# A change to a kernel

A Trainium2 kernel in raw Bass. Each change is traced through the code before it is run; then its result is given, and at the end why.

## The inputs

From the reference program:

~~~python
D_MODEL = 1024
BATCH = 1
SEQ = 512
DEPTH = 1
N_HEADS_A = D_MODEL // 128
HEAD_DIM_A = 64
A_QK_WIDTH = N_HEADS_A * 2 * HEAD_DIM_A
A_V_WIDTH = N_HEADS_A * 2 * HEAD_DIM_A
N_HEADS_B = D_MODEL // 128
DK_B = 128
DV_B = 128
B_QK_WIDTH = N_HEADS_B * DK_B
B_V_WIDTH = N_HEADS_B * DV_B
CONV_B = 4
CHUNK_B = 64
N_BRANCH = 2
D_FF = ((8 * D_MODEL // 3 + 127) // 128) * 128
CONV_FF = 3
D_PLE = 256
N_BUCKETS = 32
MAX_DISTANCE = 128
Q_BLOCK = 128
EPS = 1e-6
NEG_INF = -1e30
SPLITS = (A_QK_WIDTH, A_QK_WIDTH, A_V_WIDTH, B_QK_WIDTH, B_QK_WIDTH, B_V_WIDTH, B_V_WIDTH, N_HEADS_B, N_HEADS_B, N_BRANCH * D_MODEL)
D_IN = sum(SPLITS)
kernel_name = "hybrid_diffattn_gdn_convffn_block"
_drawn_inputs = setup_inputs
def setup_inputs(seed: int = 0) -> dict:
    key = jax.random.key(seed)
    ks = jax.random.split(key, 26)
    f32 = jnp.float32
    nrm = lambda k, shape, s: jax.random.normal(k, shape, f32) * s
    gain = lambda k, shape: 1.0 + 0.02 * jax.random.normal(k, shape, f32)
    dt = jnp.exp(jax.random.uniform(ks[10], (DEPTH, N_HEADS_B), f32, math.log(1e-3), math.log(1e-1)))
    return {
        "x": nrm(ks[0], (BATCH, SEQ, D_MODEL), 1.0),
        "p": nrm(ks[1], (DEPTH, BATCH, SEQ, D_PLE), 1.0),
        "w_in": nrm(ks[2], (DEPTH, D_MODEL, D_IN), D_MODEL ** -0.5),
        "attn_norm": gain(ks[3], (DEPTH, D_MODEL)),
        "qnorm_a": gain(ks[4], (DEPTH, HEAD_DIM_A)),
        "knorm_a": gain(ks[5], (DEPTH, HEAD_DIM_A)),
        "lam_a": nrm(ks[6], (DEPTH, 4, HEAD_DIM_A), 0.1),
        "subln_a": gain(ks[7], (DEPTH, 2 * HEAD_DIM_A)),
        "rel_bias": nrm(ks[8], (N_BUCKETS, N_HEADS_A), 0.3),
        "conv_b": nrm(ks[9], (DEPTH, CONV_B, 2 * B_QK_WIDTH + B_V_WIDTH), CONV_B ** -0.5),
        "a_log_b": jnp.log(jax.random.uniform(ks[11], (DEPTH, N_HEADS_B), f32, 1.0, 16.0)),
        "dt_bias_b": dt + jnp.log(-jnp.expm1(-dt)),
        "onorm_b": gain(ks[12], (DEPTH, DV_B)),
        "w_br_a": nrm(ks[13], (DEPTH, A_V_WIDTH, D_MODEL), A_V_WIDTH ** -0.5),
        "w_br_b": nrm(ks[14], (DEPTH, B_V_WIDTH, D_MODEL), B_V_WIDTH ** -0.5),
        "w_out": nrm(ks[15], (DEPTH, D_MODEL, D_MODEL), D_MODEL ** -0.5),
        "ffn_norm": gain(ks[16], (DEPTH, D_MODEL)),
        "w_up": nrm(ks[17], (DEPTH, D_MODEL, 2 * D_FF), D_MODEL ** -0.5),
        "conv_ff": nrm(ks[18], (DEPTH, CONV_FF, 2 * D_FF), CONV_FF ** -0.5),
        "conv_ff_bias": nrm(ks[19], (DEPTH, 2 * D_FF), 0.01),
        "w_down": nrm(ks[20], (DEPTH, D_FF, D_MODEL), D_FF ** -0.5),
        "ple_norm": gain(ks[21], (DEPTH, D_MODEL)),
        "w_ple_gate": nrm(ks[22], (DEPTH, D_MODEL, D_MODEL), D_MODEL ** -0.5),
        "w_ple_proj": nrm(ks[23], (DEPTH, D_PLE, D_MODEL), D_PLE ** -0.5),
    }
def setup_inputs(seed=0):
    import zlib
    import numpy as np
    out = dict(_drawn_inputs(seed))
    spreads = {}
    factors = {'attn_norm': 3.555,
     'qnorm_a': 7.974,
     'knorm_a': 6.906,
     'subln_a': 52.531,
     'onorm_b': 42.52,
     'ffn_norm': 12.279,
     'conv_ff_bias': 24.311,
     'ple_norm': 200.0,
     'rel_bias': 4.738,
     'p': 8.0,
     'w_ple_gate': 8.0,
     'w_ple_proj': 8.0}
    for name, (base, spread) in spreads.items():
        noise = np.random.default_rng([zlib.crc32(name.encode()), seed]).standard_normal(out[name].shape)
        drawn = base * np.exp(spread * noise) if base else spread * noise
        out[name] = __import__('jax').numpy.asarray(drawn.astype(out[name].dtype))
    for name, factor in factors.items():
        out[name] = (out[name] * factor).astype(out[name].dtype)
    return out
~~~

## The kernel

This version passes the check below. Parts that the changes do not touch are left out, as marked.

~~~python
import math
from contextlib import ExitStack
import numpy as np
import concourse.bass as bass
from concourse import mybir
F32 = mybir.dt.float32
F32R = mybir.dt.float32r
ALU = mybir.AluOpType
ACT = mybir.ActivationFunctionType
AX_X = mybir.AxisListType.X
P = 128
T = 512
NT = T // P
D = 1024
KD = D // P
H = 8
# ... lines 17 to 25 stand in the diff
KP = PLE // P
PIECE = 2
EPS = 1e-6
NEG = -1e30
LAM_INIT = 0.8 - 0.6 * math.exp(0.0)
COLS = {"qa": 0, "ka": D, "va": 2 * D, "qb": 3 * D, "kb": 4 * D, "vb": 5 * D, "zb": 6 * D,
        "ba": 7 * D, "g0": 7 * D + 16, "g1": 8 * D + 16}
C_ID, C_FLIP, C_CUM, C_HALF, C_ONES, C_MASK, C_HOT = 0, 1, 2, 3, 4, 5, 6
CONST_COLS = C_HOT * P + 384
LINE = 384
PA_ATTN, PA_FFN, PA_PLE, PA_CONV, PA_QN, PA_KN, PA_SUB, PA_ON = 0, 8, 16, 24, 120, 121, 122, 123
PA_TAP = (128, 128 + 44, 256)
PA_FBIAS = 256 + 44
def constants():
    c = np.zeros((P, CONST_COLS), np.float32)
    j, i = np.meshgrid(np.arange(P), np.arange(P), indexing="ij")
# ... lines 42 to 65 left out
class Segment:
    def __init__(self, stream, turns, slots, banks):
        self.first, self.turns, self.slots, self.banks = stream.count, turns, slots, banks
# ... lines 69 to 74 left out
    def at(self, n, turn=0):
        turn, n = turn + n // len(self.slots), n % len(self.slots)
        s, b = self.slots[n], self.banks[n]
        return Chunk(turn * len(self.slots) + (self.first + n), s,
                     turn * self.slots.count(s) + (self.slot0.get(s, 0) + self.slots[:n].count(s) + 1),
                     b, turn * self.banks.count(b) + (self.bank0.get(b, 0) + self.banks[:n].count(b)))
FIRST = ("qa", "ka", "va")
TURN = ("qb", "vb", "qa", "ka", "va", "zb")
LATE = ("qb", "vb", "zb")
# ... lines 84 to 86 left out
class Stream:
    def __init__(self):
# ... lines 89 to 93 left out
        self.keys = heads(H)
        self.first = heads(len(FIRST))
        self.lead = heads(len(TURN))
        self.heads = [heads(len(TURN)) for _ in range(H - 2)]
        self.late = heads(len(LATE))
        slots, four = [(self.count + i) % 4 for i in range(4)], [0, 1, 2, 3]
        self.mix_a = Segment(self, KD // 2, slots, [2, 1, 3, 0])
# ... lines 101 to 111 left out
FFN_FIRST = (0, 8, 16)
FFN_ORDER = (("up", 0), ("up", 1), ("down", 0), ("up", 2), ("down", 1), ("down", 2))
FFN_HALF = (0, 1, 0)
def build(nc, x, p, w_in, attn_norm, qnorm_a, knorm_a, lam_a, subln_a, rel_bias, conv_b, a_log_b,
          dt_bias_b, onorm_b, w_br_a, w_br_b, w_out, ffn_norm, w_up, conv_ff, conv_ff_bias, w_down,
          ple_norm, w_ple_gate, w_ple_proj, consts, out):
    stream = Stream()
    ctx = ExitStack()
    with ctx:
# ... lines 121 to 123 left out
        def sem(name):
            if name not in sems:
                sems[name] = ctx.enter_context(nc.semaphore(name))
            return sems[name]
# ... lines 128 to 130 left out
        hn_hi = sb("hn_hi", [P, KD, T], F32R)
        hn_lo = sb("hn_lo", [P, KD, T], F32R)
# ... lines 133 to 151 left out
        o_a = sb("o_a", [P, H + 1, T])
# ... lines 153 to 161 left out
        first = ExitStack()
        x_tok = sb("x_tok", [P, NT, D], F32, first)
        lamr = sb("lamr", [P, 4, 64], F32, first)
        slope = sb("slope", [P, H, 256], F32, first)
        prow = sb("prow", [P, 3, P], F32, first)
        hot = sb("hot", [33, LINE], F32, first)
        tab = sb("tab", [33, H], F32, first)
        line = sb("line", [H, LINE], F32, first)
        lamp = sb("lamp", [P, 2, 64], F32, first)
        ba_sb = sb("ba_sb", [16, T], F32, first)
        cum_rows = sb("cum_rows", [NT * H, P], F32, first)
        junk = sb("junk", [P, D], F32, first)
        alog = sb("alog", [P, H], F32, first)
        dtb = sb("dtb", [P, H], F32, first)
        first.close()
# ... lines 177 to 206 left out
        oa_hi, oa_lo, ob_hi, ob_lo = (
            sb(n, [P, H, T], F32R, ws) for n in ("oa_hi", "oa_lo", "ob_hi", "ob_lo"))
# ... lines 209 to 213 left out
        late = ExitStack()
        fa_hi = sb("fa_hi", [P, 16, T], F32R, late)
        fa_lo = sb("fa_lo", [P, 16, T], F32R, late)
        sqn = [sb(f"sqn{n}", [P, T], F32, late) for n in range(2)]
        rs = sb("rs", [P, T], F32, late)
        late.close()
        late = ExitStack()
        y_tok = sb("y_tok", [P, NT, D], F32, late)
        yg = sb("yg", [P, T], F32, late)
        yT = [sb(f"yT{n}", [P, T], F32, late) for n in range(2)]
        late.close()
# ... lines 225 to 230 left out
        xf = o_a[:, 1:H + 1, :].rearrange("p h (t c) -> p (h t) c", c=P)
# ... lines 232 to 255 left out
        def _(sp):
            def load(c, w, col0, k=KD, row0=0):
# ... lines 258 to 261 left out
                elif c.number > 3:
# ... lines 263 to 272 left out
            load(stream.keys.at(0), w_in0, COLS["kb"])
# ... lines 274 to 276 left out
            for n in (1, 2):
                load(stream.keys.at(n), w_in0, COLS["kb"] + n * P)
# ... lines 279 to 283 left out
            for n in (3, 4):
                load(stream.keys.at(n), w_in0, COLS["kb"] + n * P)
# ... lines 286 to 303 left out
            for n in range(5, H):
                load(stream.keys.at(n), w_in0, COLS["kb"] + n * P)
                key_rows(n - 3)
            for n, name in enumerate(FIRST):
                load(stream.first.at(n), w_in0, COLS[name])
# ... lines 309 to 318 left out
            for n, name in enumerate(LATE):
                if n == 1:
                    rows_of(H - 1)
                load(stream.late.at(n), w_in0, COLS[name] + (H - 2 + AHEAD[name]) * P)
            for seg, gate, branch in ((stream.mix_a, COLS["g0"], bra0), (stream.mix_b, COLS["g1"], brb0)):
# ... lines 324 to 334 left out
            for name, part in FFN_ORDER:
                if name == "up":
                    with sp.Fori(0, FFN_PARTS[part] // 2) as n:
                        for q in range(4):
                            first = (FFN_FIRST[part] + q // 2) * P + (q % 2) * FF
                            load(stream.up[part].at(q, n), w_up0, n * (2 * P) + first)
                    if part == 0:
                        sp.wait_ge(product_ready, stream.up[0].first)
# ... lines 343 to 361 left out
        def _(pool):
# ... lines 363 to 380 left out
            pool.memset(o_a[:, 1:H + 1, :], 0.0).then_inc(sem("xf_set"), 1)
            for c in [stream.ba.at(0)] + [stream.keys.at(n) for n in range(H)]:
                both(c)
            for c in [stream.first.at(n) for n in range(len(FIRST))] + [stream.lead.at(n) for n in range(len(TURN))]:
# ... lines 385 to 394 left out
            for n in range(len(LATE)):
                both(stream.late.at(n))
            for n in range(13):
                both(stream.mix_a.at(n))
            for n in range(13, 16):
                split(stream.mix_a.at(n))
# ... lines 401 to 412 left out
        def _(pe):
            for name in ("a_turned", "a_scores"):
                pe.sem_inc(sem(name), 1)
            def gemm(c, x_hi, x_lo, k=KD, x0=0, more=None, ready=None):
                pe.wait_ge(low_ready, c.number + 1)
                if not isinstance(c.uses, int) or c.uses > 0:
                    pe.wait_ge(bank_free[c.bank], c.uses)
                acc = bank[c.bank][:, :]
                for i in range(k):
                    if ready is not None:
                        pe.wait_ge(sem(ready[0]), ready[1] + i + 1)
                    for n, (w, xx) in enumerate(((whi, x_hi), (whi, x_lo), (wlo, x_hi))):
                        last = i == k - 1 and n == 2
                        mm = pe.matmul(acc, w[c.slot][:, i, :], xx[:, x0 + i, :],
                                       start=(i == 0 and n == 0), stop=last)
                    if i < k - 1:
                        yield
                if more is not None:
                    mm = more(acc)
                mm.then_inc(product_ready, 1)
                yield
# ... lines 434 to 440 left out
                def step(self, n=1):
                    for _ in range(n):
                        while self.gens:
                            try:
                                next(self.gens[0])
                                break
                            except StopIteration:
                                self.gens.pop(0)
# ... lines 449 to 472 left out
            run(gemm(stream.ba.at(0), hn_hi, hn_lo, ready=("h_split", 0)))
            f = Fill(*[gemm(stream.keys.at(n), hn_hi, hn_lo) for n in range(H)],
                     *[gemm(stream.first.at(n), hn_hi, hn_lo) for n in range(len(FIRST))])
# ... lines 476 to 498 left out
            def key_products(h):
# ... lines 500 to 503 left out
                elif h < 3:
# ... lines 505 to 514 left out
            for h in range(H):
# ... lines 516 to 518 left out
                if h == H - 1:
                    qk_sum(0, 0, stream.first.at(0))
                f.step(3)
            f.step(3)
            qk_sum(0, 1, stream.first.at(1))
# ... lines 524 to 529 left out
            def scores(h, i):
                if i == 0:
                    pe.wait_ge(sem("qka_ready"), h * 2 + 3)
                    pe.wait_ge(sem("oa_done"), h + 1)
                else:
                    pe.wait_ge(sem("a_wT"), h * 4 + i)
                for j in range(2):
                    s = slice(64 * j, 64 * j + 64)
                    mm = pe.matmul(bank[3 + j][:, 0:(i + 1) * P], qa[s, i * P:(i + 1) * P],
                                   ka[s, 0:(i + 1) * P], start=True, stop=True)
                mm.then_inc(sem("a_scores"), 1)
            def turn_w(h, i):
                pe.wait_ge(sem("a_w"), h * 4 + (i + 1))
                for t in range(i + 1):
                    mm = pe.transpose(bank[3][:, t * P:(t + 1) * P], pr[0][:, t * P:(t + 1) * P], ident)
                mm.then_inc(sem("a_turned"), 1)
# ... lines 546 to 552 left out
            def k_turn(h):
                pe.wait_ge(sem("k_silu"), h + 1)
                if h > 0:
                    pe.wait_ge(sem("turned_read"), h)
                else:
                    pe.wait_ge(sem("lower"), H)
                for t in range(NT):
                    mm = pe.transpose(tiles(6)[:, t, :], key(h)[:, t * P:(t + 1) * P], ident)
                mm.then_inc(sem("kb_T"), 1)
# ... lines 562 to 603 left out
                b = (5, 7)[g % 2]
                pe.wait_ge(sem("placed"), 4)
                pe.wait_ge(sem("inverse_ui"), g + 3)
                for n in range(8):
                    m = g * 8 + n
                    mm = pe.matmul(bank[b][LOW, n * HEAD:(n + 1) * HEAD], lt6[UP, m, :], xf[UP, m, UP],
                                   start=True, stop=True)
                mm.then_inc(sem("inverse_x"), 1)
            def lead_turn(at, fill):
                f = Fill(*fill)
                scores(0, 0)
                f.step(7)
                turn_w(0, 0)
                f.step(1)
                scores(0, 1)
                f.step(8)
# ... lines 620 to 633 stand in the diff
                attend(0)
                f.step(2)
                attention_sum(0)
                qk_sum(1, 1, at("ka"))
                f.step(1)
                pair_low(0)
                pair_low(1)
                f.step(2)
                pair_high(0)
                pair_high(1)
                f.step(2)
                half_low(0)
                half_low(1)
                f.step(1)
                half_high(0)
                half_high(1)
# ... lines 650 to 656 left out
            def turn(h, at, fill, attention=True, more_a=True, steps=STEPS):
                a = h + 1
                f = Fill(*fill)
                before, scan = steps
                if attention:
                    scores(a, 0)
                f.step(before[0])
                pe.wait_ge(sem("q_silu"), h + 1)
                if h > 0:
                    pe.wait_ge(sem("ob_scaled"), h)
                    pe.wait_ge(sem("ob_sq"), h)
                else:
                    pe.wait_ge(sem("k_copied"), 1)
                for t in range(NT):
                    s = slice(t * P, (t + 1) * P)
                    mm = pe.matmul(tiles(6)[:, t, :], key(h)[:, s], qb[:, s], start=True, stop=True)
                mm.then_inc(sem("qk"), 1)
                if h > 0:
                    ob_sum(h - 1)
                f.step(before[1])
                if attention:
                    turn_w(a, 0)
# ... lines 679 to 713 stand in the diff
                for t in range(NT):
                    ts = slice(t * P, (t + 1) * P)
                    if t > 0:
                        pe.wait_ge(sem("state"), h * 3 + t)
                        pe.matmul(tiles(7)[:, t, :], key(h)[:, ts], state[:, :], start=True, stop=True).then_inc(sem("ks"), 1)
                        pe.matmul(bank[6][:, ts], state[:, :], qeg[:, t, :], start=True, stop=False, skip_group_check=True)
                        f.step(scan[t][2])
                        pe.wait_ge(sem("v_rest"), h * 3 + t)
                        pe.matmul(tiles(7)[:, t, :], xf[:, h * NT + t, :], vbt[:, t, :], start=True, stop=True).then_inc(sem("v_mm"), 1)
                    f.step(scan[t][0])
                    pe.wait_ge(sem("vnew"), h * NT + (t + 1))
                    if t == 0 and h > 0:
                        pe.wait_ge(sem("ob_sum_read"), h)
                    if t < NT - 1:
                        pe.matmul(bank[5][:, 0:P], kdec[:, t, :], us[:, t, :], start=True, stop=True).then_inc(sem("kv"), 1)
                    if t == 0 and attention:
                        pe.wait_ge(sem("k_copied"), a + 1)
                    mm = pe.matmul(bank[6][:, ts], us[:, t, :], at_[:, t, :], start=(t == 0), stop=True, skip_group_check=True)
                    if t == NT - 1:
                        mm.then_inc(sem("ob_mm"), 1)
                    f.step(scan[t][1])
                    if t == 0 and attention:
                        attend(a)
                    if t == 1 and more_a:
                        qk_sum(h + 2, 1, at("ka"))
                    if t == 2 and attention:
                        attention_sum(a)
                if attention:
                    f.rest()
                return f
            def fill_of(seg, names, h=0):
                return [gemm(seg.at(n, h), hn_hi, hn_lo) for n in range(len(names))]
            def place(seg, names, h=0):
                return lambda name: seg.at(names.index(name), h)
# ... lines 748 to 758 stand in the diff
            f = turn(H - 1, None, fill, attention=False, more_a=False, steps=STEPS_LAST)
            f.step(1)
            ob_sum(H - 1)
            f.rest()
            for q in range(2):
                run(gemm(stream.mix_a.at(2 + q, 2), oa_hi, oa_lo))
            def mix(seg, n, hi, lo, ready=None):
                for q in range(2):
                    run(gemm(seg.at(q, n), hn_hi, hn_lo))
                for q in range(2):
                    run(gemm(seg.at(2 + q, n), hi, lo, ready=ready if q == 0 else None))
            with pe.Fori(3, KD // 2) as n:
                mix(stream.mix_a, n, oa_hi, oa_lo)
            mix(stream.mix_b, 0, ob_hi, ob_lo, ready=("o_split", H))
            with pe.Fori(1, KD // 2) as n:
# ... lines 774 to 780 left out
            for n in range(KD):
# ... lines 782 to 786 left out
                run(gemm(stream.out.at(n % 4, n // 4), mx_hi, mx_lo, ready=("gb_used", 2) if n == 0 else None))
            def first_of(c, stage):
                f = Fill(gemm(c, hn_hi, hn_lo, ready=("n_split", stage * KD)))
# ... lines 790 to 792 left out
            for name, part in FFN_ORDER:
                first_k, k = 8 * FFN_HALF[part], FFN_PARTS[part]
                if name == "up":
                    if part == 0:
                        first_of(stream.up[0].at(0), 0)
                        for q in range(1, 4):
                            run(gemm(stream.up[0].at(q), hn_hi, hn_lo))
                    with pe.Fori(1 if part == 0 else 0, k // 2) as n:
                        for q in range(4):
                            run(gemm(stream.up[part].at(q, n), hn_hi, hn_lo))
# ... lines 803 to 808 left out
                else:
                    pe.wait_ge(sem("fa_lo"), FFN_FIRST[part] + k)
                    with pe.Fori(0, KD // 4) as n:
                        for q in range(4):
                            run(gemm(stream.down[part].at(q, n), fa_hi, fa_lo, k, first_k))
# ... lines 814 to 819 left out
            def ple(n, q):
                if isinstance(n, int) and n + q == 0:
                    first_of(stream.ple.at(0), 1)
                else:
                    run(gemm(stream.ple.at(2 * q, n), hn_hi, hn_lo))
                run(gemm(stream.ple.at(2 * q + 1, n), p_hi, p_lo, KP))
# ... lines 826 to 834 left out
        def _(act):
            act.sem_inc(sem("a_exp"), 1)
            def done(ins, name, value):
                ins.then_inc(sem(name) if isinstance(name, str) else name, 1)
                act.wait_ge(sem(name) if isinstance(name, str) else name, value)
# ... lines 840 to 846 left out
            def high(c):
# ... lines 848 to 850 left out
                done(nc.scalar.activation(whi[c.slot][:, :, :], raw[c.slot][:, :, :], ACT.Copy), high_ready, c.number + 1)
# ... lines 852 to 875 left out
            for c in range(KD):
                act.wait_ge(sem("x_T"), c + 1)
                done(nc.scalar.activation(hn_hi[:, c, :], bank[IN_BANKS[c % len(IN_BANKS)]][:, :], ACT.Copy,
                                          scale=pt[:, PA_ATTN + c:PA_ATTN + c + 1]), "h_high", c + 1)
            def prep_qk(h, n, c):
                dst = (qa_raw, ka_raw)[n]
                act.wait_ge(product_ready, c.number + 1)
                act.wait_ge(sem("qka_ready"), h * 2 + 1)
                done(nc.scalar.activation(dst[:, :], bank[c.bank][:, :], ACT.Copy), "qka_raw", h * 2 + (n + 1))
                done(nc.scalar.activation(sqr[n][:, :], dst[:, :], ACT.Square), "a_sq", h * 2 + (n + 1))
# ... lines 886 to 890 left out
            def prep_v(h, c):
                act.wait_ge(product_ready, c.number + 1)
                done(nc.scalar.activation(va_raw[:, :], bank[c.bank][:, :], ACT.Copy), bank_free[c.bank], c.uses + 1)
                act.sem_inc(sem("va_raw"), 1)
            def v_copy(h):
                act.wait_ge(sem("va_T"), h + 1)
                done(nc.scalar.activation(va[:, :], bank[4][:, :], ACT.Copy), "va_ready", h + 1)
# ... lines 898 to 915 left out
            def keep_w(h, i):
                act.wait_ge(sem("a_turned"), h * 4 + (i + 1) + 1)
                done(nc.scalar.activation(wT[:, 0:i + 1, i * P:(i + 1) * P], tiles(3)[:, 0:i + 1, :], ACT.Copy),
# ... lines 919 to 922 left out
            def first_tap(h, n, c):
                act.wait_ge(product_ready, c.number + 1)
                if h > 0:
                    if n == 0:
                        act.wait_ge(sem("qk"), h)
                        act.wait_ge(sem("qeg"), h)
                    if n == 2:
                        act.wait_ge(sem("vb_T"), h)
                done(nc.scalar.activation((qb, key(h), vb)[n][:, :], bank[c.bank][:, :], ACT.Copy,
                                          scale=col(PA_CONV + 72 + 8 * n, h)), f"tap{n}", h + 1)
# ... lines 933 to 946 left out
            def gate_z(h, c):
# ... lines 948 to 951 left out
                nc.scalar.activation(zb[:, :], bank[c.bank][:, :], ACT.Copy)
# ... lines 953 to 961 left out
            def k_copy(h):
# ... lines 963 to 965 left out
                done(nc.scalar.activation(kT[:, :, :], tiles(6), ACT.Copy), "k_copied", h + 1)
# ... lines 967 to 985 left out
            def key_decay(h):
                act.wait_ge(sem(f"key_rows{h % 2}"), 16 * (h // 2 + 1))
                if h > 1:
                    act.wait_ge(sem("lower"), h - 1)
                for t in range(NT):
                    ins = nc.scalar.activation(decs[h % 2][:, t, :], crows[h % 2][:, t, :], ACT.Relu,
                                               bias=gates[:, G_CUM, t, h:h + 1], scale=-1.0)
                done(ins, "key_rows_read", h + 1)
                done(nc.scalar.activation(decs[h % 2][:, :, :], decs[h % 2][:, :, :], ACT.Exp, scale=-1.0), "key_dec", h + 1)
            def diagonals(h):
                m = slice(h * NT, (h + 1) * NT)
                act.wait_ge(sem("lower"), h + 1)
                nc.scalar.activation(dd[strip(1), m, 0:SUB], dd[strip(1), m, SUB:2 * SUB], ACT.Copy)
                done(nc.scalar.activation(dd[strip(3), m, 0:SUB], dd[strip(3), m, SUB:2 * SUB], ACT.Copy), "diagonals", h + 1)
            def place_rows():
                act.wait_ge(sem("xf_set"), 1)
                act.wait_ge(sem("turned_back"), 1)
                for b in (1, 0):
                    done(nc.scalar.activation(xf[strip(b), :, HEAD + SUB * b:HEAD + SUB * (b + 1)], dd[strip(b), :, 0:SUB], ACT.Copy),
                         "placed", 2 - b)
            def place_columns():
                act.wait_ge(sem("turned_back"), 2)
                for b in (2, 3):
                    done(nc.scalar.activation(xf[strip(b), :, strip(b)], li[strip(b), :, :], ACT.Copy), "placed", b + 1)
# ... lines 1010 to 1015 left out
            def pair_copy(g):
# ... lines 1017 to 1019 left out
                nc.scalar.activation(dd[strip(1), m, 0:SUB], groups(b, SUB)[strip(1), :, :], ACT.Copy)
                done(nc.scalar.activation(dd[strip(3), m, 0:SUB], groups(b, SUB)[strip(3), :, :], ACT.Copy), "inverse_ui", g + 1)
            def half_copy(g):
                b = (5, 7)[g % 2]
                act.wait_ge(sem("inverse_u"), g + 3)
                done(nc.scalar.activation(lt6[UP, 8 * g:8 * g + 8, :], groups(b, HEAD)[UP, :, :], ACT.Copy), "inverse_ui", g + 3)
            def lead_turn(at):
                softmax(0, 0)
                keep_w(0, 0)
                first_tap(0, 0, at("qb"))
                softmax(0, 1)
                keep_w(0, 1)
                first_tap(0, 2, at("vb"))
# ... lines 1033 to 1037 left out
                prep_qk(1, 0, at("qa"))
                softmax(0, 3)
                silu_exp(0, 2)
                prep_r(1, 0, at("qa"))
                keep_w(0, 3)
                v_copy(0)
                prep_qk(1, 1, at("ka"))
                attention_square(0)
                square_q(0)
                place_rows()
                pair_copy(0)
                pair_copy(1)
                place_columns()
                attention_root(0)
                prep_r(1, 1, at("ka"))
                half_copy(0)
                half_copy(1)
                prep_v(1, at("va"))
# ... lines 1056 to 1067 stand in the diff
                    ob_r(h - 1)
                if attention:
                    keep_w(a, 0)
                gate_z(h, gate_at("zb"))
                if attention:
                    first_tap(a, 0, at("qb"))
                    softmax(a, 1)
                    keep_w(a, 1)
                    silu_exp(a, 0)
                    softmax(a, 2)
                    first_tap(a, 2, at("vb"))
                    head_exps(a)
                    keep_w(a, 2)
                    k_copy(a)
                    if more_a:
                        prep_qk(h + 2, 0, at("qa"))
                    square_q(a)
                    softmax(a, 3)
                    silu_exp(a, 2)
                    keep_w(a, 3)
                    v_copy(a)
# ... lines 1089 to 1097 stand in the diff
                if more_a:
                    prep_r(h + 2, 1, at("ka"))
                act.wait_ge(sem("ob_mm"), h + 1)
                if h > 0:
                    act.wait_ge(sem("ob_done"), h + 1)
                done(nc.scalar.activation(sqo[:, :], bank[6][:, :], ACT.Square), "ob_sq", h + 1)
                if more_a:
                    prep_v(h + 2, at("va"))
                if not attention:
                    gate_a(2)
                    gate_a(3)
            def gate_a(n):
                c, g = stream.mix_a.at(n % 2, n // 2), sqr[n % 2][:, :]
                act.wait_ge(product_ready, c.number + 1)
                if n >= 2:
                    act.wait_ge(sem("ga_used"), n - 1)
                done(nc.scalar.activation(g, bank[c.bank][:, :], ACT.Exp, scale=-1.0), bank_free[c.bank], c.uses + 1)
                link(nc.scalar.activation(g, g, ACT.Ln, bias=sm[:, 29:30]))
# ... lines 1116 to 1136 stand in the diff
            key_norms()
            prep_r(0, 1, stream.first.at(1))
            prep_v(0, stream.first.at(2))
            places = [place(stream.lead, TURN)] + [place(stream.heads[h], TURN) for h in range(H - 2)] + [place(stream.late, LATE)]
            lead_turn(places[0])
            for h in range(H - 2):
                turn(h, places[h + 1], places[h])
            turn(H - 2, places[H - 1], places[H - 2], more_a=False)
            turn(H - 1, None, places[H - 1], attention=False, more_a=False)
            ob_r(H - 1)
            def mix(seg, n, made, used, ahead, own=2):
                for q in range(2):
                    c = seg.at(q, n)
                    act.wait_ge(product_ready, c.number + 1)
                    act.wait_ge(sem(used), n * 2 + (q - 1 + ahead))
                    done(nc.scalar.activation(sg[q][:, :], bank[c.bank][:, :], ACT.Sigmoid), bank_free[c.bank], c.uses + 1)
# ... lines 1153 to 1160 left out
            mix(stream.mix_a, 2, "ga_made", "ga_used", 0, own=0)
            act.wait_ge(sem("ob_done"), H + 1)
            for k in range(H):
                done(nc.scalar.activation(ob_hi[:, k, :], o_b[:, k, :], ACT.Copy), "o_high", H + k + 1)
            with act.Fori(3, KD // 2) as n:
                mix(stream.mix_a, n, "ga_made", "ga_used", 0)
# ... lines 1167 to 1169 left out
            def split_x1(stage, n, gain):
                act.wait_ge(sem("x1_ready"), stage * KD + n + 1)
                done(nc.scalar.activation(hn_hi[:, n, :], x1[:, n, :], ACT.Copy, scale=pt[:, gain + n:gain + n + 1]),
# ... lines 1173 to 1186 left out
            for name, part in FFN_ORDER:
                if name == "up":
                    seg = stream.up[part]
                    for pair in range(FFN_PARTS[part]):
# ... lines 1191 to 1199 left out
                        done(nc.scalar.activation(fa_hi[:, 8 * FFN_HALF[part] + pair, :], tn[:, :], ACT.Copy),
                             "fa_hi", f + 1)
                    if part == 0:
                        for c in range(KP):
                            act.wait_ge(sem("p_T"), c + 1)
                            done(nc.scalar.activation(p_hi[:, c, :], bank[5 + c][:, :], ACT.Copy), "p_high", c + 1)
                elif part < 2:
# ... lines 1207 to 1227 left out
        def _(dve):
            for name in ("ob_done", "qka_ready", "oa_done", "yT"):
# ... lines 1230 to 1233 left out
            def done(ins, name, value):
                ins.then_inc(sem(name) if isinstance(name, str) else name, 1)
                dve.wait_ge(sem(name) if isinstance(name, str) else name, value)
# ... lines 1237 to 1265 left out
            for c in range(KD):
# ... lines 1267 to 1270 left out
                done(V.scalar_tensor_tensor(out=hn_lo[:, c, :], in0=bank[IN_BANKS[c % len(IN_BANKS)]][:, :],
                                            scalar=pt[:, PA_ATTN + c:PA_ATTN + c + 1],
                                            in1=hn_hi[:, c, :].bitcast(F32), op0=ALU.mult, op1=ALU.subtract),
# ... lines 1274 to 1392 left out
            def substitute(j0, j1):
                for j in range(j0, j1):
                    n, w = SUB - 1 - j, j + 1
                    part = prod[:, 0:n * w].rearrange("p (i c) -> p i c", c=w)
                    link(V.tensor_tensor(part, li[:, w:SUB, j:w].to_broadcast([P, n, w]),
                                         xs[:, j:w, 0:w].to_broadcast([P, n, w]), ALU.mult))
                    link(V.tensor_tensor(xs[:, w:SUB, 0:w], xs[:, w:SUB, 0:w], part, ALU.subtract))
# ... lines 1400 to 1406 left out
                dve.wait_ge(sem("inverse_x"), g + 1)
                V.tensor_scalar(xf[strip(0), m, SUB:2 * SUB], groups(b, SUB)[strip(0), :, :], -1.0, None, ALU.mult)
                link(V.tensor_scalar(xf[strip(2), m, 3 * SUB:P], groups(b, SUB)[strip(2), :, :], -1.0, None, ALU.mult))
                done(V.transpose(xf[strip(1), m, HEAD:HEAD + SUB], xf[strip(0), m, SUB:2 * SUB]), "pairs", g + 1)
            def half_take(g):
                b = (5, 7)[g % 2]
                dve.wait_ge(sem("inverse_x"), g + 3)
                done(V.tensor_scalar(xf[LOW, 8 * g:8 * g + 8, UP], groups(b, HEAD)[LOW, :, :], -1.0, None, ALU.mult),
                     "xf_ready", g + 1)
            def finish_ob(h):
                dve.wait_ge(sem("ob_r"), h + 1)
                done(V.tensor_tensor(dyn(o_b, h), dyn(o_b, h), sqo[:, :], ALU.mult), "ob_done", h + 2)
            def attention_scale(h):
                dve.wait_ge(sem("oa_r"), h + 1)
                done(V.scalar_tensor_tensor(out=dyn(o_a, h),
# ... lines 1422 to 1432 stand in the diff
                substitute(12, 14)
                combine(0, 1)
                steps(conv(0, 0, at("qb")))
                maxima(0, 2)
                substitute(14, 17)
                combine(0, 2)
                steps(conv(0, 2, at("vb")))
                maxima(0, 3)
                steps(finish_silu(0, 0))
                substitute(17, 19)
                combine(0, 3)
                substitute(19, 31)
                turn_back()
                steps(finish_silu(0, 2))
                decay(0)
                pair_take(0)
                pair_take(1)
                prep(1, 0)
                half_take(0)
                half_take(1)
                attention_scale(0)
                prep(1, 1)
                half_take(2)
                half_take(3)
            def turn(h, at, attention=True, more_a=True):
                a = h + 1
                if attention:
                    maxima(a, 0)
                dve.wait_ge(sem("qk"), h + 1)
                dve.wait_ge(sem("dec"), h + 1)
                done(V.tensor_tensor(flat(at_), bank[6][:, :], flat(dec), ALU.mult), "qk_read", h + 1)
                dve.wait_ge(sem("eg"), h + 1)
# ... lines 1465 to 1470 stand in the diff
                if attention:
                    if h > 0:
# ... lines 1473 to 1479 stand in the diff
                if attention:
                    combine(a, 1)
                    steps(conv(a, 0, at("qb")))
                    maxima(a, 2)
                    steps(finish_silu(a, 0))
                    combine(a, 2)
                    steps(conv(a, 2, at("vb")))
                    maxima(a, 3)
# ... lines 1488 to 1495 stand in the diff
                    side = finish_silu(a, 2) + [lambda: decay(a)]
                else:
                    side = [lambda: None] + [lambda q=q: mix_a(q, stream.mix_a.at(2 + q), sqr[q]) for q in range(2)]
                if more_a:
                    side.append(lambda: prep(h + 2, 0))
                dve.wait_ge(sem("v_mm"), h * NT + 1)
                done(V.tensor_copy(us[:, 0, :], tiles(7)[:, 0, :]), "vnew", h * NT + 1)
                for t in range(NT):
                    if t > 0:
                        dve.wait_ge(sem("ks"), h * 3 + t)
                        done(V.scalar_tensor_tensor(out=vbt[:, t, :], in0=tiles(7)[:, t, :],
                                                    scalar=gates[:, G_EXP, t, h:h + 1], in1=vbt[:, t, :],
                                                    op0=ALU.mult, op1=ALU.subtract), "v_rest", h * 3 + t)
                        dve.wait_ge(sem("v_mm"), h * NT + t + 1)
                        done(V.tensor_scalar(us[:, t, :], tiles(7)[:, t, :], -1.0, None, ALU.mult), "vnew", h * NT + t + 1)
                    if side:
                        side.pop(0)()
                    if t < NT - 1:
                        dve.wait_ge(sem("kv"), h * 3 + (t + 1))
                        if t == 0:
                            done(V.tensor_copy(state[:, :], bank[5][:, 0:P]), "state", h * 3 + 1)
                        else:
                            done(V.scalar_tensor_tensor(out=state[:, :], in0=state[:, :], scalar=egl[:, h % 2, t, :],
                                                        in1=bank[5][:, 0:P], op0=ALU.mult, op1=ALU.add),
                                 "state", h * 3 + (t + 1))
                if attention:
# ... lines 1522 to 1527 stand in the diff
                done(V.scalar_tensor_tensor(out=sqo[:, :], in0=sqb[h % 2][:, :], scalar=EPS * P * P, in1=sqo[:, :],
                                            op0=ALU.mult, op1=ALU.add), "ob_mixed", h + 1)
            def finish_z(h):
                dve.wait_ge(sem("z_sigmoid"), h + 1)
                done(V.tensor_tensor(zb[:, :], zb[:, :], silu[1][:, :], ALU.mult), "zb_ready", h + 1)
            def low_a(chunks):
                for k in chunks:
                    dve.wait_ge(sem("o_high"), k + 1)
                    done(V.tensor_tensor(oa_lo[:, k, :], o_a[:, k, :], oa_hi[:, k, :].bitcast(F32), ALU.subtract),
                         "o_split", k + 1)
            def mix_a(n, c, gate):
                dve.wait_ge(sem("ga_made"), n + 1)
                dve.wait_ge(product_ready, c.number + 1)
                done(V.tensor_tensor(dyn(o_a, n), gate[:, :], bank[c.bank][:, :], ALU.mult), bank_free[c.bank], c.uses + 1)
                dve.sem_inc(sem("ga_used"), 1)
            def place(seg, names, h=0):
                return lambda name: seg.at(names.index(name), h)
            dve.wait_ge(sem("cum_T"), 1)
            done(V.tensor_copy(cum_rows[:, :], bank[5][0:NT * H, P:2 * P]), "cum_turned", 1)
            for h in range(H):
                steps(conv(h, 1, stream.keys.at(h)))
# ... lines 1549 to 1560 left out
            lead_turn(place(stream.lead, TURN))
            for h in range(H - 2):
                turn(h, place(stream.heads[h], TURN))
            turn(H - 2, place(stream.late, LATE), more_a=False)
            turn(H - 1, None, attention=False, more_a=False)
            finish_ob(H - 1)
            mix_a(2, stream.mix_a.at(2, 1), sqr[0])
            mix_a(3, stream.mix_a.at(3, 1), sqr[1])
            def low_b(chunks):
                for k in chunks:
                    dve.wait_ge(sem("o_high"), H + k + 1)
                    done(V.tensor_tensor(ob_lo[:, k, :], o_b[:, k, :], ob_hi[:, k, :].bitcast(F32), ALU.subtract),
                         "o_split", H + k + 1)
            for k in range(4, KD):
                mix_a(k, stream.mix_a.at(2 + k % 2, k // 2), sg[k % 2])
                if k in (5, 6):
                    low_b(range(4 * k - 20, 4 * k - 16))
            def mix_b_turn(n):
                for q in range(2):
# ... lines 1580 to 1583 left out
                    link(V.tensor_tensor(sg[q][:, :], sg[q][:, :], dyn(o_a, k), ALU.add))
# ... lines 1585 to 1589 left out
            def low(stage, c, gain):
                dve.wait_ge(sem("n_high"), stage * KD + c + 1)
                done(V.scalar_tensor_tensor(out=hn_lo[:, c, :], in0=x1[:, c, :], scalar=pt[:, gain + c:gain + c + 1],
                                            in1=hn_hi[:, c, :].bitcast(F32), op0=ALU.mult, op1=ALU.subtract),
# ... lines 1594 to 1604 left out
            for n in range(KD):
                c = stream.out.at(n % 4, n // 4)
                dve.wait_ge(sem("x_turned"), n + 1)
                if n == 0:
                    dve.wait_ge(product_ready, stream.out.first)
# ... lines 1610 to 1644 left out
            for name, part in FFN_ORDER:
                if name == "up":
                    if part == 2:
                        dve.wait_ge(product_ready, stream.up[2].first)
# ... lines 1649 to 1716 left out
~~~

## The check

Each version is built for the chip and then run in the instruction-level simulator with its race detector on. The run must end, and the outputs must be finite and agree with the reference within bounds. A version can fail by a data race, a semaphore race, a deadlock, NaN or inf, wrong values, a read of memory that it has not written, or a refusal by the build. The simulator fills memory that was never written with NaN and refuses most reads of bytes that still belong to an earlier tile.

## Change 1, to the kernel above

~~~diff
--- before.py
+++ after.py
@@ -17,9 +17,9 @@
 HEAD = 64
 SUB = 32
 ROWS = 4 * H
-STEPS = ((2, 3, 1, 3, 5, 1, 3, 5, 1, 4, 5), ((1, 1), (1, 1, 1), (1, 1, 1), (1, 1, 1)))
-STEPS_LATE = ((2, 3, 1, 2, 4, 1, 2, 3, 1, 2, 2), ((0, 0), (1, 1, 1), (1, 1, 1), (1, 1, 1)))
-STEPS_LAST = ((2, 3, 2, 3, 4, 1, 3, 3, 1, 2, 1), ((1, 1), (2, 2, 2), (2, 2, 2), (2, 2, 2)))
+STEPS = ((2, 3, 1, 8, 1, 8, 1, 9), ((1, 1), (1, 1, 1), (1, 1, 1), (1, 1, 1)))
+STEPS_LATE = ((2, 3, 1, 7, 1, 8, 1, 8), ((0, 0), (1, 1, 1), (1, 1, 1), (1, 1, 1)))
+STEPS_LAST = ((2, 3, 2, 7, 1, 5, 1, 3), ((1, 1), (2, 2, 2), (2, 2, 2), (2, 2, 2)))
 FF = 2816
 KF = FF // P
 PLE = 256
@@ -620,14 +620,13 @@
                 turn_w(0, 1)
                 f.step(1)
                 scores(0, 2)
-                f.step(8)
+                f.step(9)
                 turn_w(0, 2)
                 f.step(1)
                 scores(0, 3)
                 k_turn(0)
-                f.step(4)
+                f.step(8)
                 qk_sum(1, 0, at("qa"))
-                f.step(4)
                 turn_w(0, 3)
                 v_turn(0)
                 f.step(2)
@@ -679,35 +678,31 @@
                 f.step(before[2])
                 if attention:
                     scores(a, 1)
-                f.step(before[3])
                 pe.wait_ge(sem("vb_ready"), h + 1)
                 pe.wait_ge(sem("qk_read"), h + 1)
                 for t in range(NT):
                     mm = pe.transpose(tiles(6)[:, t, :], vb[:, t * P:(t + 1) * P], ident)
                 mm.then_inc(sem("vb_T"), 1)
+                f.step(before[3])
+                if attention:
+                    turn_w(a, 1)
                 f.step(before[4])
                 if attention:
-                    turn_w(a, 1)
+                    scores(a, 2)
+                    k_turn(a)
                 f.step(before[5])
                 if attention:
-                    scores(a, 2)
+                    turn_w(a, 2)
                 f.step(before[6])
-                if attention:
-                    k_turn(a)
-                f.step(before[7])
-                if attention:
-                    turn_w(a, 2)
-                f.step(before[8])
                 if attention:
                     scores(a, 3)
                 pe.wait_ge(sem("xf_ready"), H // 2)
                 pe.wait_ge(sem("xf_set"), 3)
                 pe.wait_ge(sem("turned_read"), h + 1)
                 pe.matmul(tiles(7)[:, 0, :], xf[:, h * NT, :], vbt[:, 0, :], start=True, stop=True).then_inc(sem("v_mm"), 1)
-                f.step(before[9])
+                f.step(before[7])
                 if more_a:
                     qk_sum(h + 2, 0, at("qa"))
-                f.step(before[10])
                 if attention:
                     turn_w(a, 3)
                     v_turn(a)
@@ -748,11 +743,12 @@
             lead_turn(place(stream.lead, TURN), fill_of(stream.lead, TURN))
             for h in range(H - 2):
                 turn(h, place(stream.heads[h], TURN), fill_of(stream.heads[h], TURN))
-            turn(H - 2, place(stream.late, LATE), fill_of(stream.late, LATE) + [gemm(stream.mix_a.at(0, 0), hn_hi, hn_lo)],
+            turn(H - 2, place(stream.late, LATE), fill_of(stream.late, LATE) + [gemm(stream.mix_a.at(q, 0), hn_hi, hn_lo) for q in range(2)],
                  more_a=False, steps=STEPS_LATE)
             fill = []
             for n in range(2):
-                fill += [gemm(stream.mix_a.at(q, n), hn_hi, hn_lo) for q in range(1 - n, 2)]
+                if n > 0:
+                    fill += [gemm(stream.mix_a.at(q, n), hn_hi, hn_lo) for q in range(2)]
                 fill += [gemm(stream.mix_a.at(2 + q, n), oa_hi, oa_lo, ready=("o_split", 0) if n + q == 0 else None)
                          for q in range(2)]
             fill += [gemm(stream.mix_a.at(q, 2), hn_hi, hn_lo) for q in range(2)]
@@ -1056,12 +1052,14 @@
                 half_copy(2)
                 half_copy(3)
                 decay_exp(0)
+            def high_a(chunks):
+                for k in chunks:
+                    act.wait_ge(sem("oa_done"), k + 2)
+                    done(nc.scalar.activation(oa_hi[:, k, :], o_a[:, k, :], ACT.Copy), "o_high", k + 1)
             def turn(h, at, gate_at, attention=True, more_a=True):
                 a = h + 1
                 if not attention:
-                    act.wait_ge(sem("oa_done"), H + 1)
-                    for k in range(H):
-                        done(nc.scalar.activation(oa_hi[:, k, :], o_a[:, k, :], ACT.Copy), "o_high", k + 1)
+                    high_a(range(H - 1, H))
                 if attention:
                     softmax(a, 0)
                 if h > 0:
@@ -1089,9 +1087,15 @@
                     if more_a:
                         prep_r(h + 2, 0, at("qa"))
                         prep_qk(h + 2, 1, at("ka"))
+                    if not more_a:
+                        high_a(range(2))
                     attention_square(a)
                     decay_exp(a)
+                    if not more_a:
+                        high_a(range(2, 4))
                     attention_root(a)
+                    if not more_a:
+                        high_a(range(4, H - 1))
                 else:
                     gate_a(0)
                     gate_a(1)
@@ -1116,21 +1120,22 @@
                 done(nc.scalar.activation(g, g, ACT.Exp, scale=-1.0), "ga_made", n + 1)
             def place(seg, names, h=0):
                 return lambda name: seg.at(names.index(name), h)
+            first_tap(0, 1, stream.keys.at(0))
             for h in range(H):
-                first_tap(h, 1, stream.keys.at(h))
                 if h == 1:
                     act.wait_ge(sem("g_cum"), 1)
                     link(nc.scalar.activation(plane(G_EXP), plane(G_CUM), ACT.Exp))
                     act.wait_ge(sem("g_cum"), 2)
                     link(nc.scalar.activation(plane(G_KD), plane(G_T), ACT.Exp))
                 silu_exp(h, 1)
+                if h < H - 1:
+                    first_tap(h + 1, 1, stream.keys.at(h + 1))
                 if h > 1:
                     diagonals(h - 2)
-                if h > 0:
-                    key_decay(h - 1)
+                for k in ((), (0, 1))[h] if h < 2 else (h,):
+                    key_decay(k)
+            prep_qk(0, 0, stream.first.at(0))
             diagonals(H - 2)
-            key_decay(H - 1)
-            prep_qk(0, 0, stream.first.at(0))
             diagonals(H - 1)
             prep_r(0, 0, stream.first.at(0))
             prep_qk(0, 1, stream.first.at(1))
@@ -1422,11 +1427,11 @@
                                             in0=bank[3][:, :], scalar=gsub, in1=pr[1][:, :],
                                             op0=ALU.mult, op1=ALU.mult), "oa_done", h + 2)
             def lead_turn(at):
-                substitute(0, 4)
+                substitute(0, 2)
                 prep(0, 1)
-                substitute(4, 7)
+                substitute(2, 6)
                 maxima(0, 0)
-                substitute(7, 9)
+                substitute(6, 9)
                 combine(0, 0)
                 substitute(9, 12)
                 maxima(0, 1)
@@ -1465,6 +1470,8 @@
                 done(V.tensor_tensor(flat(qeg), qb[:, :], flat(eg), ALU.mult), "qeg", h + 1)
                 if attention:
                     combine(a, 0)
+                else:
+                    low_a(range(2, 4))
                 dve.wait_ge(sem("k_copied"), h + 1)
                 done(V.tensor_tensor(kdec[:, :, :], kT[:, :, :], gcols(G_KD, h).to_broadcast([P, NT, P]), ALU.mult),
                      "kb_read", h + 1)
@@ -1473,7 +1480,7 @@
                         finish_ob(h - 1)
                     maxima(a, 1)
                 else:
-                    low_a(range(6))
+                    low_a(range(4, 6))
                 dve.wait_ge(sem("vb_T"), h + 1)
                 done(V.tensor_tensor(vbt[:, :, :], tiles(6), kroot[:, h * NT:(h + 1) * NT].unsqueeze(2).to_broadcast([P, NT, P]),
                                      ALU.mult), "turned_read", h + 1)
@@ -1488,8 +1495,8 @@
                     finish_z(h)
                     combine(a, 3)
                 else:
+                    low_a(range(6, 8))
                     finish_ob(h - 1)
-                    low_a(range(6, 8))
                     finish_z(h)
                 side = []
                 if attention:
@@ -1522,6 +1529,8 @@
                     attention_scale(a)
                 if more_a:
                     prep(h + 2, 1)
+                elif attention:
+                    low_a(range(2))
                 dve.wait_ge(sem("ob_sq"), h + 1)
                 done(V.scalar_tensor_tensor(out=dyn(o_b, h), in0=bank[6][:, :], scalar=col(PA_ON), in1=zb[:, :],
                                             op0=ALU.mult, op1=ALU.mult), "ob_scaled", h + 1)
~~~

### Trace

1. Hunks in diff order.
- `STEPS`, `STEPS_LATE` and `STEPS_LAST` shrink from 11 to 8 entries of fill steps before the scan.
- PE `lead_turn`: steps 8→9 and 4→8, and the 4 after `qk_sum(1, 0)` goes.
- PE `turn`: vb transposes (bank 6, `vb_T`) move ahead of `before[3]`, and `k_turn(a)` joins `scores(a, 2)`.
- PE fills: `mix_a.at(1, 0)` moves from the last turn's fill into the late one.
- ACT: new `high_a` splits the `oa_hi` copies over two turns (`oa_done`, `o_high`).
- ACT key loop: `first_tap(h + 1, 1)`, `key_decay` and `prep_qk(0, 0)` come earlier.
- DVE: `substitute` ranges are recut, and `low_a` is split into 0–1, 2–3, 4–5 and 6–7 (`o_split`).

2. Step totals. Old `STEPS` sums to 2+3+1+3+5+1+3+5+1+4+5 = 33; new 2+3+1+8+1+8+1+9 = 33. Old late is 23, new 31, and the late fill grows from 32 to 40 steps (five gemms of 8). Late scan steps are 0+3+3+3 = 9, and 31+9 = 40, so the fill is used up. Last: 25 becomes 24, with one gemm fewer in the fill.

3. Order of `product_ready`. Old order is mix_a 0 | 1, 2, 3 | 0, 1, 2, 3 of the next trip. New is 0, 1 | 2, 3 | 0, 1, 2, 3. The chunk numbers rise in the same sequence, so no count is displaced.

4. Ordinary turn: does moving the vb transposes starve anyone? They wait `vb_ready` ≥ h+1 and `qk_read` ≥ h+1. DVE makes `qk_read` after `maxima(a, 0)`, and `scores(a, 0)` and the qk matmuls are already issued. `k_turn(a)` waits `turned_read` ≥ h+1. It follows `scores(a, 2)`, whose wait on `a_wT` needs `combine(a, 1)`, which DVE issues after `turned_read`. Both waits are met.

5. Does fill step 33, the first of `va`, now before `qk_sum(h + 2, 0)`, wait on a bank that `prep_r` frees? The bank list of `heads` is left out. If gemms rotate over three banks, `va` reuses the bank of `vb`, freed by `conv(a, 2)`, which does not need that sum. The printed lines do not settle this.

6. ACT key loop. `key_decay(h)` for h>1 waits `lower` ≥ h-1, the same value that `diagonals(h - 2)` just waited for. Heads 0 and 1 are taken at h=1, after `g_cum`. Heads 2 to 7 are taken once each, so `key_dec` counts stay 1..8. Whether PE reaches keys gemm 2 without `key_dec` of head 0 depends on omitted lines.

7. `substitute` covers 0–2, 2–6, 6–9, 9–12 and onward; every column is still taken once in order. `prep(0, 1)` only moves between two of them.

8. `high_a` in turn H-2 takes ranges 0–1, 2–3 and 4–6, waiting `oa_done` ≥ k+2, at most 8 for k=6. `attention_scale(6)` ran a turn earlier and gives 8. `high_a(range(7, 8))` in turn H-1 waits for 9, given by `attention_scale(7)` at the end of DVE turn H-2. `o_high` runs 1..8. This holds.

9. Turn H-1 on PE (h=7, `STEPS_LAST` before = (2, 3, 2, 7, 1, 5, 1, 3)). The fill now begins with `gemm(stream.mix_a.at(2, 0), oa_hi, oa_lo, ready=("o_split", 0))`, because `if n > 0:` removes the gate gemms for n=0. In `gemm`, each i does `pe.wait_ge(sem(ready[0]), ready[1] + i + 1)`, three matmuls, then a yield. One step is one i.
- `f.step(before[0])`, 2 steps: i=0, 1, wait `o_split` ≥ 2.
- qk matmuls, `ob_sum(6)`.
- `f.step(before[1])`, 3 steps: i=2, 3, 4, wait up to `o_split` ≥ 5.
- `f.step(before[2])`, 2 steps: i=5, 6, wait up to `o_split` ≥ 7.
- only then the vb transposes and `mm.then_inc(sem("vb_T"), 1)`, the eighth increment.

10. The same turn on DVE. `low_a(range(2))` at the end of turn H-2 gives `o_split` 2. In turn H-1, after `qk_read` and `qeg`, `low_a(range(2, 4))` gives 4. After `kdec`, `low_a(range(4, 6))` gives 6. The next line is `dve.wait_ge(sem("vb_T"), h + 1)`, that is ≥ 8. `low_a(range(6, 8))`, which would give 7 and 8, stands after that wait, in the later else branch before `finish_ob(h - 1)`.

11. Does anything else close the gap? PE raises `vb_T` once per turn: seven from h=0..6, the eighth behind the wait for `o_split` ≥ 7. The printed PE start increments cover only `a_turned` and `a_scores`. `o_split` is raised by `low_a` with value k+1 and later by `low_b` with H+k+1, so its count before chunk 6 is exactly 6; any head start would contradict those values. PE waits for 7 while DVE waits for `vb_T` 8. Each engine's queue is in program order, so neither gets past.

12. Was the old count safe? The old last fill began with the 8 steps of `mix_a.at(1, 0)`, which have no `ready`. Steps before the old vb transposes were 2+3+2+3 = 10, so only i=0, 1 of `at(2, 0)` were reached, needing `o_split` 2 against `low_a(range(6))`. Dropping that gemm moved the o_split-gated one eight steps earlier, and the new 7 leading steps reach i=6. Is a miscount by one possible, so that i=6 falls after the transposes? `if i < k - 1: yield` with k=8 yields after each of i=0..6, and `step` calls `next` once per unit. The context line `f.step(before[2])` stands above the transposes. Seven steps reach i=6.

13. Remaining places. `mix_a.at(1, 0)` on bank 1 in the late fill: the old last turn started it before `ob_sum(6)`, so its bank cannot have depended on `gate_z(7)`, which follows `ob_r(6)`. Nothing printed shows a new hazard there. The new `high_a` and `low_a` operands are the same SBUF buffers, legal as before.

14. Weighing. The cycle in steps 9–11 needs no particular timing: PE blocks on `o_split` ≥ 7, DVE on `vb_T` ≥ 8. No race seen in the printed lines comes earlier. The forecast is a deadlock in the last head's turn.

Verdict before the run: it deadlocks (chance of passing: 4 in 100).

### Result

The version deadlocked.

~~~text
DeadlockException: Deadlock detected!
simulate(): machine quiescent with 17 timeline(s) still parked — deadlock:
  Core 0: PE waits for DVE, DVE waits for PE.
  The program has branches, so an instruction said to be still to come may never run.
  Core 0: PE is stuck at I-4226 (Matmult, kernel.py:426): o_split (Sem193) is 6 and must be >= 7. DVE I-10167 (TensorTensor, kernel.py:1545) would add 1, but comes 2 instructions af
~~~

## Trying a fix

Steps 9 to 11 found this fault. The message shows PE stuck on `o_split` at 6, needing 7; DVE's I-10167, the `low_a` subtraction, would raise it but stands behind the wait for `vb_T`. The repair must leave at most six gated steps before PE's vb transposes, so one step of `STEPS_LAST` moves behind them.

~~~diff
--- before.py
+++ after.py
@@ -20,5 +20,5 @@
 STEPS = ((2, 3, 1, 8, 1, 8, 1, 9), ((1, 1), (1, 1, 1), (1, 1, 1), (1, 1, 1)))
 STEPS_LATE = ((2, 3, 1, 7, 1, 8, 1, 8), ((0, 0), (1, 1, 1), (1, 1, 1), (1, 1, 1)))
-STEPS_LAST = ((2, 3, 2, 7, 1, 5, 1, 3), ((1, 1), (2, 2, 2), (2, 2, 2), (2, 2, 2)))
+STEPS_LAST = ((2, 3, 1, 8, 1, 5, 1, 3), ((1, 1), (2, 2, 2), (2, 2, 2), (2, 2, 2)))
 FF = 2816
 KF = FF // P
~~~

Now 2+3+1 = 6 steps reach i=5 and need `o_split` 6, which `low_a(range(4, 6))` gives before DVE waits for `vb_T`. The transposes then release DVE, whose `low_a(range(6, 8))` serves i=6 and i=7. The total stays 24, so `mix_a.at(2, 1)` still begins in scan turn 2, after DVE's `mix_a` with n=0 frees bank 3. The remaining risk is a race or bank wait later in the last turn that the deadlock hid. Chance of passing: 86 in 100.

The patched version passed the check.

The run confirms that one fill step moved behind the transposes cures the cycle; nothing was run on a chip, and no hunk was tested alone. It adds no wait and gives up only the place of trip i=6 ahead of them. "The repair must leave at most six gated steps" is too strong: moving `low_a(range(6, 8))` before DVE's `vb_T` wait would also mend it, since ACT's `high_a(range(H - 1, H))` does not need `vb_T` 8.

## Why change 1 failed

The rule comes from the code: each queue's waits stand in program order, so a gated trip may precede an increment only if the gate's producer reaches its count without that increment. Before the change, the eight steps of `mix_a.at(1, 0)`, which have no `ready`, stood in front and kept the gated trips back. A chip would hang too: the Trainium skill's page on debugging hangs lists unsatisfiable semaphore waits as a cause.

The trace in hindsight. The forecast of a deadlock was right, and steps 9 to 12 decided it; they hold.

Recounted: `STEPS` 33 and 33, late 23 and 31, last 25 and 24, late fill 40. The patched version keeps 24 in the last turn.

Step 5 (`va` bank before `qk_sum`), step 6 (`key_dec` against the keys gemms) and step 13 (bank 1 of `mix_a.at(1, 0)`) rested partly on left-out lines. The patched version keeps those edits and passes, so the check found no fault in them.

To carry over. When a gemm is moved or removed in an interleaved fill, or its step counts change, recount which trip of a gated gemm falls before each increment that the gate's producer waits for, and compare its threshold with what that producer has issued before its own wait.
